# Redistribution of the gate-projection quarters over the delta steps, a split load of constants and parameters in the prologue, and removal of unused semaphores, helpers and a scratch memset

A Trainium2 kernel in raw Bass, reviewed for correctness before it was run.

## The reference

~~~python
import math
import jax, jax.numpy as jnp
from jax import lax
import numpy as np
D_MODEL = 1024
BATCH = 1
SEQ = 2048
DEPTH = 1
DEC_BATCH = 8
DEC_SEQ = 4
PAST_LEN = 8192
PAGE_SIZE = 128
N_META = 16
EPS = 1e-6
HEAD_DIM = 64
N_HEADS_A = D_MODEL // 2 // HEAD_DIM
N_KV_HEADS = N_HEADS_A // 4
GROUP = N_HEADS_A // N_KV_HEADS
WINDOW = 128
BLOCK = 128
ROPE_THETA = 10000.0
SWA_CACHE = min(WINDOW, PAST_LEN)
DK = 128
DV = 128
N_HEADS_B = D_MODEL // 2 // DV
CONV_W = 4
CHUNK = 64
D_FF = -(-8 * D_MODEL // (3 * 256)) * 256
Q_A = N_HEADS_A * HEAD_DIM
KV_A = N_KV_HEADS * HEAD_DIM
QK_B = N_HEADS_B * DK
V_B = N_HEADS_B * DV
CONV_DIM = 2 * QK_B + V_B
IN_SIZES = (Q_A, KV_A, KV_A, CONV_DIM, V_B, N_HEADS_B, N_HEADS_B, 2 * D_MODEL)
IN_DIM = sum(IN_SIZES)
kernel_name = 'hybrid_swa_sink_gated_deltanet_step'
def _rms_norm(x, w):
    xf = x.astype(jnp.float32)
    y = xf * lax.rsqrt(jnp.mean(xf * xf, axis=-1, keepdims=True) + EPS)
    return (y * w.astype(jnp.float32)).astype(x.dtype)
def _gated_rms_norm(o, z, w):
    of = o.astype(jnp.float32)
    y = of * lax.rsqrt(jnp.mean(of * of, axis=-1, keepdims=True) + EPS) * w.astype(jnp.float32)
    return (y * jax.nn.silu(z.astype(jnp.float32))).astype(z.dtype)
def _l2norm(x):
    return x * lax.rsqrt(jnp.sum(x * x, axis=-1, keepdims=True) + EPS)
def _rope(x, pos):
    half = HEAD_DIM // 2
    inv = ROPE_THETA ** (-jnp.arange(half, dtype=jnp.float32) / half)
    ang = pos.astype(jnp.float32)[:, None] * inv[None, :]
    cos = jnp.cos(ang)[None, :, None, :]
    sin = jnp.sin(ang)[None, :, None, :]
    xf = x.astype(jnp.float32)
    x1, x2 = xf[..., :half], xf[..., half:]
    return jnp.concatenate([x1 * cos - x2 * sin, x2 * cos + x1 * sin], axis=-1).astype(x.dtype)
def _sink_softmax(s, sinks, mask):
    sk = sinks.astype(jnp.float32).reshape(N_KV_HEADS, GROUP, 1, 1)
    s = jnp.where(mask, s, -jnp.inf)
    m = jnp.maximum(jnp.max(s, axis=-1, keepdims=True), sk)
    p = jnp.exp(s - m)
    return p / (jnp.sum(p, axis=-1, keepdims=True) + jnp.exp(sk - m))
def _swa_prompt(q, k, v, sinks):
    B, T = q.shape[:2]
    nb = -(-T // BLOCK)
    pad = ((0, 0), (0, nb * BLOCK - T), (0, 0), (0, 0))
    qb = jnp.pad(q, pad).reshape(B, nb, BLOCK, N_KV_HEADS, GROUP, HEAD_DIM)
    kb = jnp.pad(k, pad).reshape(B, nb, BLOCK, N_KV_HEADS, HEAD_DIM)
    vb = jnp.pad(v, pad).reshape(B, nb, BLOCK, N_KV_HEADS, HEAD_DIM)
    def band(x):
        prev = jnp.concatenate([jnp.zeros_like(x[:, :1]), x[:, :-1]], axis=1)
        return jnp.concatenate([prev, x], axis=2)
    kband, vband = band(kb), band(vb)
    qi = jnp.arange(BLOCK)[:, None]
    kj = jnp.arange(2 * BLOCK)[None, :]
    rel = qi + BLOCK - kj
    in_win = (rel >= 0) & (rel <= WINDOW)
    first = jnp.arange(nb)[:, None, None] == 0
    mask = in_win[None] & ~(first & (kj < BLOCK)[None])
    s = jnp.einsum('bnqkgd,bnskd->bnkgqs', qb, kband, preferred_element_type=jnp.float32) * (HEAD_DIM ** -0.5)
    p = _sink_softmax(s, sinks, mask[None, :, None, None])
    o = jnp.einsum('bnkgqs,bnskd->bnqkgd', p.astype(v.dtype), vband)
    return o.reshape(B, nb * BLOCK, Q_A)[:, :T]
def _swa_sample(q, k, v, k_past, v_past, sinks):
    B, L = q.shape[:2]
    kc = jnp.concatenate([k_past.astype(k.dtype), k], axis=1)
    vc = jnp.concatenate([v_past.astype(v.dtype), v], axis=1)
    qg = q.reshape(B, L, N_KV_HEADS, GROUP, HEAD_DIM)
    qi = jnp.arange(L)[:, None]
    kj = jnp.arange(SWA_CACHE + L)[None, :]
    rel = qi + SWA_CACHE - kj
    mask = (rel >= 0) & (rel <= WINDOW)
    s = jnp.einsum('bqkgd,bskd->bkgqs', qg, kc, preferred_element_type=jnp.float32) * (HEAD_DIM ** -0.5)
    p = _sink_softmax(s, sinks, mask)
    o = jnp.einsum('bkgqs,bskd->bqkgd', p.astype(v.dtype), vc).reshape(B, L, Q_A)
    return o, kc[:, -SWA_CACHE:], vc[:, -SWA_CACHE:]
def _short_conv(u, past, w):
    T = u.shape[1]
    up = jnp.concatenate([past.astype(u.dtype), u], axis=1)
    y = up[:, 0:T] * w[0]
    for i in range(1, CONV_W):
        y = y + up[:, i:i + T] * w[i]
    return jax.nn.silu(y), up[:, T:]
def _gated_delta_chunk(S, q, k, v, g, beta):
    L = q.shape[2]
    gc = jnp.cumsum(g, axis=-1)
    incl = jnp.tril(jnp.ones((L, L), dtype=bool))
    strict = jnp.tril(jnp.ones((L, L), dtype=bool), -1)
    diff = gc[..., :, None] - gc[..., None, :]
    decay = jnp.where(incl, jnp.exp(jnp.where(incl, diff, 0.0)), 0.0)
    kk = jnp.einsum('bhid,bhjd->bhij', k, k)
    a_mat = jnp.where(strict, beta[..., :, None] * decay * kk, 0.0) + jnp.eye(L, dtype=jnp.float32)
    eg = jnp.exp(gc)
    rhs = beta[..., None] * (v - eg[..., None] * jnp.einsum('bhid,bhde->bhie', k, S))
    u = lax.linalg.triangular_solve(a_mat, rhs, left_side=True, lower=True, unit_diagonal=True)
    qk = jnp.einsum('bhid,bhjd->bhij', q, k) * decay
    o = eg[..., None] * jnp.einsum('bhid,bhde->bhie', q, S) + jnp.einsum('bhij,bhje->bhie', qk, u)
    w_last = jnp.exp(gc[..., -1:] - gc)
    S_new = jnp.exp(gc[..., -1])[..., None, None] * S + jnp.einsum('bhjd,bhj,bhje->bhde', k, w_last, u)
    return S_new, o
def _delta_prompt(S0, q, k, v, g, beta):
    m = N_META
    S, o_meta = _gated_delta_chunk(S0, q[:, :, :m], k[:, :, :m], v[:, :, :m], g[:, :, :m], beta[:, :, :m])
    def to_chunks(x):
        x = x[:, :, m:]
        B, H, T = x.shape[:3]
        x = x.reshape((B, H, T // CHUNK, CHUNK) + x.shape[3:])
        return jnp.moveaxis(x, 2, 0)
    xs = (to_chunks(q), to_chunks(k), to_chunks(v), to_chunks(g), to_chunks(beta))
    S, o = lax.scan(lambda c, t: _gated_delta_chunk(c, *t), S, xs)
    o = jnp.moveaxis(o, 0, 2)
    o = o.reshape(o.shape[0], o.shape[1], -1, DV)
    return S, jnp.concatenate([o_meta, o], axis=2)
def _layer(h, pos, k_past, v_past, s0, conv_past, w, prompt):
    (norm_mix, w_in, conv_w, a_log, dt_bias, sinks, gdn_norm,
     w_oa, w_ob, w_out, norm_ffn, w_gate, w_up, w_down) = w
    B, T, _ = h.shape
    xn = _rms_norm(h, norm_mix)
    split_idx = np.cumsum(IN_SIZES)[:-1].tolist()
    qa, ka, va, qkv_b, z, a, b, gate_logits = jnp.split(xn @ w_in, split_idx, axis=-1)
    qa = _rope(qa.reshape(B, T, N_HEADS_A, HEAD_DIM), pos)
    ka = _rope(ka.reshape(B, T, N_KV_HEADS, HEAD_DIM), pos)
    va = va.reshape(B, T, N_KV_HEADS, HEAD_DIM)
    if prompt:
        oa = _swa_prompt(qa, ka, va, sinks)
        k_state, v_state = ka[:, -SWA_CACHE:], va[:, -SWA_CACHE:]
    else:
        oa, k_state, v_state = _swa_sample(qa, ka, va, k_past, v_past, sinks)
    cb, conv_state = _short_conv(qkv_b, conv_past, conv_w)
    qb, kb, vb = jnp.split(cb, [QK_B, 2 * QK_B], axis=-1)
    def heads(x, d):
        return jnp.swapaxes(x.reshape(B, T, N_HEADS_B, d), 1, 2).astype(jnp.float32)
    qb = _l2norm(heads(qb, DK)) * (DK ** -0.5)
    kb = _l2norm(heads(kb, DK))
    vb = heads(vb, DV)
    beta = jnp.swapaxes(jax.nn.sigmoid(b.astype(jnp.float32)), 1, 2)
    g = jnp.swapaxes(-jnp.exp(a_log.astype(jnp.float32))
                     * jax.nn.softplus(a.astype(jnp.float32) + dt_bias.astype(jnp.float32)), 1, 2)
    if prompt:
        s_new, ob = _delta_prompt(s0.astype(jnp.float32), qb, kb, vb, g, beta)
    else:
        s_new, ob = _gated_delta_chunk(s0.astype(jnp.float32), qb, kb, vb, g, beta)
    ob = jnp.swapaxes(ob, 1, 2).astype(h.dtype)
    ob = _gated_rms_norm(ob, z.reshape(B, T, N_HEADS_B, DV), gdn_norm).reshape(B, T, V_B)
    ga, gb = jnp.split(jax.nn.sigmoid(gate_logits), 2, axis=-1)
    h = h + (ga * (oa @ w_oa) + gb * (ob @ w_ob)) @ w_out
    hn = _rms_norm(h, norm_ffn)
    h = h + (jax.nn.silu(hn @ w_gate) * (hn @ w_up)) @ w_down
    return h, k_state, v_state, s_new.astype(h.dtype), conv_state
def setup_inputs(seed: int = 0) -> dict:
    key = jax.random.key(seed)
    ks = jax.random.split(key, 24)
    f32 = jnp.float32
    def nrm(k, shape, scale):
        return jax.random.normal(k, shape, f32) * scale
    dt = jnp.exp(jax.random.uniform(ks[11], (DEPTH, N_HEADS_B), f32, math.log(1e-3), math.log(1e-1)))
    return {
        'x_prompt': nrm(ks[0], (BATCH, SEQ, D_MODEL), 1.0),
        'x_sample': nrm(ks[1], (DEC_BATCH, DEC_SEQ, D_MODEL), 1.0),
        'cache_swa_k': nrm(ks[2], (DEPTH, DEC_BATCH, SWA_CACHE, N_KV_HEADS, HEAD_DIM), 1.0),
        'cache_swa_v': nrm(ks[3], (DEPTH, DEC_BATCH, SWA_CACHE, N_KV_HEADS, HEAD_DIM), 1.0),
        'state_delta': nrm(ks[4], (DEPTH, DEC_BATCH, N_HEADS_B, DK, DV), 0.1),
        'state_conv': nrm(ks[5], (DEPTH, DEC_BATCH, CONV_W - 1, CONV_DIM), 1.0),
        'meta_tokens': nrm(ks[6], (N_META, D_MODEL), 1.0),
        'norm_mix': 1.0 + nrm(ks[7], (DEPTH, D_MODEL), 0.02),
        'w_in': nrm(ks[8], (DEPTH, D_MODEL, IN_DIM), D_MODEL ** -0.5),
        'conv_w': nrm(ks[9], (DEPTH, CONV_W, CONV_DIM), CONV_W ** -0.5),
        'a_log': jnp.log(jax.random.uniform(ks[10], (DEPTH, N_HEADS_B), f32, 1.0, 16.0)),
        'dt_bias': dt + jnp.log(-jnp.expm1(-dt)),
        'sinks': nrm(ks[12], (DEPTH, N_HEADS_A), 0.5),
        'gdn_norm': 1.0 + nrm(ks[13], (DEPTH, DV), 0.02),
        'w_oa': nrm(ks[14], (DEPTH, Q_A, D_MODEL), Q_A ** -0.5),
        'w_ob': nrm(ks[15], (DEPTH, V_B, D_MODEL), V_B ** -0.5),
        'w_out': nrm(ks[16], (DEPTH, D_MODEL, D_MODEL), D_MODEL ** -0.5),
        'norm_ffn': 1.0 + nrm(ks[17], (DEPTH, D_MODEL), 0.02),
        'w_gate': nrm(ks[18], (DEPTH, D_MODEL, D_FF), D_MODEL ** -0.5),
        'w_up': nrm(ks[19], (DEPTH, D_MODEL, D_FF), D_MODEL ** -0.5),
        'w_down': nrm(ks[20], (DEPTH, D_FF, D_MODEL), D_FF ** -0.5),
        'norm_final': 1.0 + nrm(ks[21], (D_MODEL,), 0.02),
    }
def reference(x_prompt, x_sample, cache_swa_k, cache_swa_v, state_delta, state_conv,
              meta_tokens, norm_mix, w_in, conv_w, a_log, dt_bias, sinks, gdn_norm,
              w_oa, w_ob, w_out, norm_ffn, w_gate, w_up, w_down, norm_final):
    B = x_prompt.shape[0]
    meta = jnp.broadcast_to(meta_tokens.astype(x_prompt.dtype)[None], (B, N_META, D_MODEL))
    hp = jnp.concatenate([meta, x_prompt], axis=1)
    hs = x_sample
    pos_p = jnp.arange(hp.shape[1], dtype=jnp.int32)
    pos_s = PAST_LEN + jnp.arange(hs.shape[1], dtype=jnp.int32)
    kp_l, vp_l, sp_l, cp_l = [], [], [], []
    ks_l, vs_l, ss_l, cs_l = [], [], [], []
    for l in range(DEPTH):
        w = (norm_mix[l], w_in[l], conv_w[l], a_log[l], dt_bias[l], sinks[l], gdn_norm[l],
             w_oa[l], w_ob[l], w_out[l], norm_ffn[l], w_gate[l], w_up[l], w_down[l])
        s0_p = jnp.zeros((B, N_HEADS_B, DK, DV), jnp.float32)
        c0_p = jnp.zeros((B, CONV_W - 1, CONV_DIM), hp.dtype)
        hp, kp, vp, sp, cp = _layer(hp, pos_p, None, None, s0_p, c0_p, w, True)
        hs, kn, vn, sn, cn = _layer(hs, pos_s, cache_swa_k[l], cache_swa_v[l], state_delta[l], state_conv[l], w, False)
        kp_l.append(kp); vp_l.append(vp); sp_l.append(sp); cp_l.append(cp)
        ks_l.append(kn); vs_l.append(vn); ss_l.append(sn); cs_l.append(cn)
    y_prompt = _rms_norm(hp, norm_final)[:, N_META:]
    y_sample = _rms_norm(hs, norm_final)
    return (y_prompt, y_sample,
            jnp.stack(kp_l), jnp.stack(vp_l), jnp.stack(sp_l), jnp.stack(cp_l),
            jnp.stack(ks_l), jnp.stack(vs_l), jnp.stack(ss_l), jnp.stack(cs_l))
_drawn_inputs = setup_inputs
def setup_inputs(seed=0):
    import zlib
    import numpy as np
    out = dict(_drawn_inputs(seed))
    spreads = {}
    factors = {'sinks': 167.185, 'gdn_norm': 8.0, 'norm_ffn': 4.048, 'norm_final': 20.779}
    for name, (base, spread) in spreads.items():
        noise = np.random.default_rng([zlib.crc32(name.encode()), seed]).standard_normal(out[name].shape)
        drawn = base * np.exp(spread * noise) if base else spread * noise
        out[name] = __import__('jax').numpy.asarray(drawn.astype(out[name].dtype))
    for name, factor in factors.items():
        out[name] = (out[name] * factor).astype(out[name].dtype)
    return out
~~~

## The kernel before

This version passed the check below.

Parts that the change does not touch are left out, as marked.

~~~python
import numpy as np
import concourse.bass as bass
from concourse import mybir
F32, F32R = mybir.dt.float32, mybir.dt.float32r
ALU, ACT = mybir.AluOpType, mybir.ActivationFunctionType
AX = mybir.AxisListType
P = 128
DM, SEQ, DFF = 1024, 2048, 2816
NMETA, NB, NL = 16, 8, 4
NS = NMETA + NB * NL
NG, NT = 4, 4
GROWS = NT * P
W = NS + GROWS
KD = DM // P
HD, NHA, NKV, GQ = 64, 8, 2, 4
WIN = 128
NH = 4
CH = 64
KVAB = 2 * NKV * HD + 2 * NH
NCONV = 12
CW = 4
PAST = 8192
EPS = 1e-6
SCALE = HD ** -0.5
BIG = 1e30
FFC, FFK = 2, DFF // P // 2
LEVELS = (1, 2, 4, 8, 16, 32)
SLEVELS = (1, 2, 4, 8)
QUARTERS = (1, 2, 2, 0, 0, 1, 1, 1, 1, 1, 1, 0, 1, 1, 1, 1, 0, 1)
assert sum(QUARTERS) * NT == 64
IN_DELTA = dict(inputs=2, scores=(3, 8), exp=(5, 10), transposes=(6, 11), values=(7, 13))
IN_DELTA_S = dict(inputs=1, scores=(2, 6), exp=(3, 7), transposes=(4, 8), values=(5, 13))
SMALL_AT = 3
assert SMALL_AT + NHA < NCONV
IN_CONV = dict(inputs=4, scores=(5, 7), exp=(5, 7), transposes=(6, 8), values=(7, 9))
C_Q, C_CONV, C_Z, C_A, C_GATE = 0, 768, 2304, 2816, 2824
UNITS = ([("a1", i) for i in range(4)] + [("a2", i) for i in range(3)] + [("conv", j) for j in range(NCONV)]
         + [("gate", j) for j in range(16)] + [("z", j) for j in range(4)]
         + [(s, i) for i in range(4) for s in ("oa", "ob")]
         + [("out", i) for i in range(8)])
for _c in range(FFC):
    UNITS += [(s, _c * FFK + j) for j in range(FFK) for s in ("wg", "wu")]
    UNITS += [("down", _c * 12 + i) for i in range(12)]
UNIT_AT = {u: n for n, u in enumerate(UNITS)}
NU = len(UNITS)
RAW, HL, AHEAD = 2, 3, 2
PRE = 2
assert PRE == RAW == HL - 1 and NU % HL == 0 and NU % RAW == 1
CONST = {}
def const_columns():
    i = np.arange(P)[:, None]
    j = np.arange(P)[None, :]
    parts = [("ident", np.eye(P))]
    def chunked(tag, n, cid):
        same = cid[:, None] == cid[None, :]
        a, b = np.arange(n)[:, None], np.arange(n)[None, :]
# ... lines 57 to 84 left out
def rope_tables():
# ... lines 86 to 90 left out
    small = np.concatenate([rows(np.arange(NMETA)), rows(PAST + np.tile(np.arange(NL), NB))])
    main = rows(NMETA + np.arange(SEQ)).reshape(NG, NT, P, HD).transpose(0, 2, 1, 3)
    return np.ascontiguousarray(small), np.ascontiguousarray(main.reshape(NG, P, NT * HD))
PCOL = {}
# ... lines 95 to 97 left out
NPCOL = sum(w for _, w in PCOL.values())
def program(nc, d):
# ... lines 100 to 116 left out
    S = place("S", [P, NH, P])
# ... lines 118 to 188 left out
    o = r_c + (NT + 1) * DM * 4
    pre = [place(f"pre{s}", [P, CW - 1 + GROWS], F32, o + s * (GROWS + 8) * 4) for s in range(2)]; o += 2 * (GROWS + 8) * 4
    cy = [place(f"cy{s}", [P, W], F32, o + s * W * 4) for s in range(2)]; o += 2 * W * 4
    preM = [place(f"preM{s}", [P, CW - 1 + NMETA], F32, o + s * 96) for s in range(2)]; o += 192
    preS = [place(f"preS{s}", [P, NB, CW - 1 + NL], F32, o + s * 224) for s in range(2)]; o += 448
    sqc = place("sqc", [P, W], F32, o); o += W * 4
    assert o <= r_c + 2 * 8 * W * 4
    o = r_c
    q4 = {}
    for n in ("qn", "kn", "qe", "kb", "kw", "bv", "qT", "kTd", "qeT", "dA", "dT", "m0", "m1", "WT", "U0", "u"):
        q4[n] = place("d_" + n, [P, NH, P], F32, o); o += NH * P * 4
    X, Y, PT = (place(n, [P, NH, P], F32, r_c + i * NH * P * 4) for i, n in enumerate(("X", "Y", "PT")))
    kTS = place("kTS", [P, NS], F32, o)
    junk = place("junk", [P, P], F32, o + 512)
    qTt = place("qTt", [P, GQ, P], F32, o + 1024)
    qTs = place("qTs", [P, GQ, NS], F32, o + 1024)
    assert o + 1024 + GQ * P * 4 <= r_c + 2 * 8 * W * 4
    if at[0] > end:
        raise ValueError(f"SBUF is over by {at[0] - end}")
    bank = [nc.alloc_psum_tensor(f"bank{b}", [P, 512], F32) for b in range(8)]
    sems = {}
    def sem(name):
        if name not in sems:
            sems[name] = nc.alloc_semaphore(name)
        return sems[name]
    for n in range(RAW):
        sem(f"raw_in{n}")
    for n in """hi_done lo_done unit_started const_in x_in0 x_in1 x_in2 x_in3 x_inS rope_in conv_state_in hx_in hxS_in kv_out y_out end_out
        ahead_in0 ahead_in1 ahead_hi yS_out
        s_cache_in s_state_in s_mask_in v_meta_in nfin_in
        act_step dve_step pool_step pool_w pe_step
        sq_done rr_done xs_done xs_ps xh_done xl_done
        a_ps a_rd ab_rd beta_done rope_done
        conv_ps conv_rd conv_y conv_post tail_done zero_done
        attT_ps att_in sc_ps sc_done pexp_done pT_ps pT_rd0 pT_rd1 pv_ps oa_done e_done att_m
        nat_ps G_ps sq8_done rr8_done gsc_done arg_done dec_done scal_done natq_done
        bt_ps bt_rd kk_ps A_done QK_done X_done Y_ps Y_done m_done PT_ps PT_done D_ps DT_ps XY_done
        WU_ps WT_rd U_rd WS_ps u_done o_ps dS_ps S_done osq_done orr_done ob_done
        gate_ps gate_e gate_done
        z_ps z_silu obT_ps ob_lo oaT_ps oT_hi oT_lo prod_done
        mix_ps mixS_ps mix_rd mix_f mix_hi mix_lo state_out act_g dve_g gate_eS act_pre gsc_in ob_hi dve_S
        out_ps h_done
        ff_ps_g ff_ps_u sg_done hf_done hid_hi hid_lo down_ps h2_done
        sqc_done sum_ps gc_ps gc_in sums_in rs_done eg_done ysq_done yrr_done y_done S_start kwm_done masked_done""".split():
        sem(n)
    nums = sorted(s.num for s in sems.values())
    assert nums == list(range(nums[0], nums[-1] + 1))
    n_sems = len(sems)
    def c(name, n=None):
        a, w = CONST[name]
        return cm[:, a:a + (n or w)]
    def p(name, i=0, n=None):
        a, w = PCOL[name]
        return pr[:, a + i:a + i + (n or w - i)]
    def bc(ap, shape):
        return ap.unsqueeze(2).broadcast_to(shape)
    def bh(ap, shape):
        return ap.unsqueeze(1).broadcast_to(shape)
    def hd(ap, k=NH):
        return ap.rearrange("p (h e) -> p h e", h=k)
    n_of = lambda t: NS if t == "S" else P
    slot = lambda t: 0 if t == "S" else t + 1
    col = lambda t: 0 if t == "S" else NS + P * t
    NORM_A, NORM_B = (1, 3, 4), (5, 6, 7)
    def norm_square(act, t, k, src, junk_):
        n = n_of(t)
        act.activation(junk_[0:n, :], src, ACT.Square, accum_out=ss[0:n, k:k + 1]).then_inc(sem("sq_done"), 1)
    def norm_scale(dve, t, k, dst, src):
        n = n_of(t)
        dve.wait_ge(sem("rr_done"), k + 1)
        nc.vector.tensor_scalar(dst, src, rr[0:n, k:k + 1], None, ALU.mult).then_inc(sem("xs_done"), 1)
    def norm_transposes(pe, claim, t, k, q, src, banks):
        n = n_of(t)
        pe.wait_ge(sem("xs_done"), k + 1)
        for half in range(2):
            b = banks[(2 * q + half) % 3]
            claim(b, "xl_done", 4 * (2 * k + half + 1))
            for x in range(4):
                kk = 4 * half + x
                last = nc.tensor.transpose(bank[b][:, n * x:n * (x + 1)], src[0:n, P * kk:P * (kk + 1)], c("ident")[0:n, 0:n])
            last.then_inc(sem("xs_ps"), 1)
    def norm_hi(act, t, k, q, dst, w, banks):
        n = n_of(t)
        cs = slice(col(t), col(t) + n)
        for half in range(2):
            b = banks[(2 * q + half) % 3]
            act.wait_ge(sem("xs_ps"), 2 * k + half + 1)
            for x in range(4):
                kk = 4 * half + x
                act.activation(dst[0][:, kk, cs], bank[b][:, n * x:n * (x + 1)], ACT.Copy, scale=p(w, kk, 1)).then_inc(sem("xh_done"), 1)
    def norm_lo(dve, t, k, q, dst, w, banks):
        n = n_of(t)
        cs = slice(col(t), col(t) + n)
        for half in range(2):
            b = banks[(2 * q + half) % 3]
            dve.wait_ge(sem("xh_done"), 4 * (2 * k + half + 1))
            for x in range(4):
                kk = 4 * half + x
                nc.vector.scalar_tensor_tensor(dst[1][:, kk, cs], bank[b][:, n * x:n * (x + 1)], p(w, kk, 1),
                                               dst[0][:, kk, cs].bitcast(F32), ALU.mult, ALU.subtract).then_inc(sem("xl_done"), 1)
    def make_claim(pe):
        released = {}
# ... lines 291 to 295 left out
    def last_square(act, order):
        for q, t in enumerate(order):
            if q:
                act.wait_ge(sem("ysq_done"), q)
            n = n_of(t)
            act.activation(sqy[0:n, :], h[0:n, slot(t), :], ACT.Square, accum_out=ss[0:n, q:q + 1]).then_inc(sem("ysq_done"), 1)
    def last_root(pool, order):
        for q, t in enumerate(order):
            pool.wait_ge(sem("ysq_done"), q + 1)
            pool_root(pool, rr[0:n_of(t), q:q + 1], ss[0:n_of(t), q:q + 1], n_of(t), 1.0 / DM, 1).then_inc(sem("yrr_done"), 1)
    def last_scale(dve, order):
        dve.wait_ge(sem("nfin_in"), 16)
        for q, t in enumerate(order):
            n = n_of(t)
            dve.wait_ge(sem("yrr_done"), q + 1)
            nc.vector.scalar_tensor_tensor(yout[t][0:n, :], h[0:n, slot(t), :], rr[0:n, q:q + 1], nfin[0:n, :], ALU.mult,
                                           ALU.mult).then_inc(sem("y_done"), 1)
    pool_steps = [0]
    def pool_link(pool, ins):
        pool_steps[0] += 1
        ins.then_inc(sem("pool_step"), 1)
        pool.wait_ge(sem("pool_step"), pool_steps[0])
    def pool_root(pool, dst, src, n, mul, w):
        pool_link(pool, nc.gpsimd.tensor_scalar(dst, src, mul, EPS, ALU.mult, ALU.add))
        return nc.gpsimd.tensor_tensor(dst, dst, nhalf[0:n, 0:w], ALU.pow)
    def ahead_hi(act, n):
        act.wait_ge(sem(f"ahead_in{n}"), 16)
        act.copy(wh[n][:], raw[:, n, :]).then_inc(sem("ahead_hi"), 1)
    def ahead_lo(dve, n):
        dve.wait_ge(sem("ahead_hi"), n + 1)
        nc.vector.tensor_tensor(wl[n][:], raw[:, n, :], wh[n][:].bitcast(F32), ALU.subtract)
    def prologue():
        tiles = ["S"] + list(range(NT))
        with nc.Block() as block:
            @block.sync
            def _(sp):
                sp.dma_start(cm[:], d["consts"]).then_inc(sem("const_in"), 16)
                sp.dma_start(pr[:], d["params"]).then_inc(sem("const_in"), 16)
                sp.dma_start(xt0["S"][0:NMETA, :], d["meta_tokens"]).then_inc(sem("x_inS"), 16)
                sp.dma_start(xt0["S"][NMETA:NS, :], d["x_sample"]).then_inc(sem("x_inS"), 16)
                for t in range(NT):
                    sp.dma_start(xt0[t][:], d["x_prompt"][0, t]).then_inc(sem(f"x_in{t}"), 16)
                for n in range(PRE):
                    sp.dma_start(raw[:, n, :], d["wstream"][n]).then_inc(sem(f"ahead_in{n}"), 16)
            @block.tensor
            def _(pe):
                claim = make_claim(pe)
                pe.wait_ge(sem("const_in"), 32)
                for q, t in enumerate(tiles):
                    norm_transposes(pe, claim, t, q, q, xt0[t], NORM_B)
            @block.scalar
            def _(act):
                act.wait_ge(sem("const_in"), 32)
                act.activation(nal[:], p("alog"), ACT.Exp).then_inc(sem("act_step"), 1)
                for q, t in enumerate(tiles):
                    act.wait_ge(sem(f"x_in{t}"), 32 if t == "S" else 16)
                    if q:
                        act.wait_ge(sem("sq_done"), q)
                    norm_square(act, t, q, xt0[t][0:n_of(t), :], sqx0)
                    if q:
                        norm_hi(act, tiles[q - 1], q - 1, q - 1, xnT, "nmix", NORM_B)
                norm_hi(act, tiles[-1], NT, NT, xnT, "nmix", NORM_B)
                for n in range(PRE):
                    ahead_hi(act, n)
            @block.gpsimd
            def _(pool):
                pool_steps[0] = 0
                pool_link(pool, nc.gpsimd.memset(nhalf[:], -0.5))
                nc.gpsimd.memset(vn[:], 0.0)
                nc.gpsimd.memset(kT[:], 0.0)
                for q, t in enumerate(tiles):
                    n = n_of(t)
                    pool.wait_ge(sem("sq_done"), q + 1)
                    pool_root(pool, rr[0:n, q:q + 1], ss[0:n, q:q + 1], n, 1.0 / DM, 1).then_inc(sem("rr_done"), 1)
            @block.vector
            def _(dve):
                dve.wait_ge(sem("act_step"), 1)
                nc.vector.tensor_scalar(nal[:], nal[:], -1.0, None, ALU.mult)
                for q, t in enumerate(tiles):
                    norm_scale(dve, t, q, xt0[t][0:n_of(t), :], xt0[t][0:n_of(t), :])
# ... lines 376 to 380 left out
    def epilogue():
        with nc.Block() as block:
            @block.sync
            def _(sp):
                sp.dma_start(nfin[:], d["norm_final"]).then_inc(sem("nfin_in"), 16)
                sp.dma_start(d["dp_out"], S[:]).then_inc(sem("end_out"), 16)
                sp.dma_start(d["cp_out"], tail[:]).then_inc(sem("end_out"), 16)
                for t in range(NT):
                    sp.wait_ge(sem("y_done"), t + 1)
                    sp.dma_start(d["yp_out"][NG - 1, t], yout[t][:]).then_inc(sem("y_out"), 16)
                sp.wait_ge(sem("y_out"), 16 * NT)
                sp.wait_ge(sem("end_out"), 32)
            @block.scalar
            def _(act):
                last_square(act, range(NT))
            @block.gpsimd
            def _(pool):
                pool_steps[0] = 0
                last_root(pool, range(NT))
            @block.vector
            def _(dve):
                last_scale(dve, range(NT))
    def group(g, first):
        tiles = (["S"] if first else []) + list(range(NT))
        ix = {t: i for i, t in enumerate(tiles)}
        F = int(first)
        MAIN = slice(NS, W)
        SM = slice(0, NS)
        WA = W // 2 if first else GROWS
        CA = slice(W - WA, W)
        CB = slice(0, W - WA)
        live = slice(0, W) if first else MAIN
        tl = tiles[1:] + tiles[:1] if first else tiles
        nbs = [0, 1, 3, 4]
        LV = {t: (SLEVELS if t == "S" else LEVELS)[1:] for t in tiles}
        levels_before = lambda t: sum(len(LV[x]) for x in tiles[:ix[t]])
        spans = [(P, slice(1, NT + 1), "")] + ([(NS, slice(0, 1), "S")] if first else [])
        round_of = lambda t, gk: NHA * F + NKV * t + gk
        after = lambda t: 0 if t == "S" else t + 1 if t + 1 < NT else None
        B4K, B4G, B4S = 256, 384, 392
        with nc.Block() as block:
            @block.sync
            def _(sp):
                def weights(name, i):
                    while weights.n <= UNIT_AT[(name, i)]:
                        n = weights.n
                        if n >= PRE + RAW:
                            sp.wait_ge(sem("lo_done"), n - RAW - PRE + 1)
                        sp.dma_start(raw[:, n % RAW, :], d["wstream"][n]).then_inc(sem(f"raw_in{n % RAW}"), 16)
                        weights.n += 1
                weights.n = PRE
                weights("a1", 3)
                if first:
                    sp.dma_start(rope_t[0:NS, 0, :], d["rope_s"]).then_inc(sem("rope_in"), 16)
                    sp.dma_start(kcT[:], d["kcT"]).then_inc(sem("s_cache_in"), 16)
                    sp.dma_start(vc[:], d["vc"]).then_inc(sem("s_cache_in"), 16)
                    sp.dma_start(smask[:], d["smask"]).then_inc(sem("s_mask_in"), 16)
                    sp.dma_start(csin[:], d["csin"]).then_inc(sem("conv_state_in"), 16)
                    sp.dma_start(Sb[:], d["state_delta"]).then_inc(sem("s_state_in"), 16)
                sp.dma_start(rope_t[:, 1:, :], d["rope_m"][g].rearrange("p (t c) -> p t c", t=NT)).then_inc(sem("rope_in"), 16)
                if not first:
                    sp.dma_start(nfin[:], d["norm_final"]).then_inc(sem("nfin_in"), 16)
                    for t in range(NT):
                        weights("a2", max(t - 1, 0))
                        sp.wait_ge(sem("y_done"), t + 1)
                        sp.dma_start(d["yp_out"][g - 1, t], yout[t][:]).then_inc(sem("y_out"), 16)
                weights("conv", NCONV - 1)
                weights("gate", 3)
                if first:
                    sp.wait_ge(sem("tail_done"), NCONV)
                    sp.dma_start(d["cs_out"], csout[:]).then_inc(sem("kv_out"), 16)
                    sp.wait_ge(sem("a_rd"), 2 * len(tiles))
                    sp.dma_start(vn[P - NMETA:P, 1, :], qkv[0:NMETA, 0, 640:768]).then_inc(sem("v_meta_in"), 16)
                    sp.wait_ge(sem("rope_done"), 1)
                    for b in range(NB):
                        rows = slice(NMETA + NL * b, NMETA + NL * (b + 1))
                        sp.dma_start(d["ks_out"][b, WIN - NL:], qkv[rows, 0, 512:640]).then_inc(sem("kv_out"), 16)
                        sp.dma_start(d["vs_out"][b, WIN - NL:], qkv[rows, 0, 640:768]).then_inc(sem("kv_out"), 16)
                    sp.dma_start(d["ks_out"][:, 0:WIN - NL], d["kc"][:, NL:]).then_inc(sem("kv_out"), 16)
                    sp.dma_start(d["vs_out"][:, 0:WIN - NL], d["vcn"][:, NL:]).then_inc(sem("kv_out"), 16)
                    sp.wait_ge(sem("S_done"), 1)
                    sp.dma_start(d["ds_out"], Sb[:]).then_inc(sem("state_out"), 16)
                sp.wait_ge(sem("rope_done"), len(tiles))
                sp.dma_start(d["kp_out"], qkv[:, NT, 512:640]).then_inc(sem("kv_out"), 16)
                sp.dma_start(d["vp_out"], qkv[:, NT, 640:768]).then_inc(sem("kv_out"), 16)
                weights("out", 3)
                sp.wait_ge(sem("mix_rd"), 16)
                sp.dma_start(h[:, 1:, :], d["x_prompt"][g].rearrange("t p n -> p t n")).then_inc(sem("hx_in"), 16)
                if first:
                    sp.dma_start(h[0:NMETA, 0, :], d["meta_tokens"]).then_inc(sem("hxS_in"), 16)
                    sp.dma_start(h[NMETA:NS, 0, :], d["x_sample"]).then_inc(sem("hxS_in"), 16)
                weights("wu", 1)
                weights("down", 13)
                sp.wait_ge(sem("unit_started"), UNIT_AT[("down", 12)] + 1)
                for t in range(NT):
                    sp.dma_start(xt[t][:], d["x_prompt"][g + 1, t]).then_inc(sem(f"x_in{t}"), 16)
                    weights("down", 14 + t)
                if first:
                    sp.dma_start(nfin[:], d["norm_final"]).then_inc(sem("nfin_in"), 16)
                weights("down", 23)
                for n in (1, 0):
                    sp.wait_ge(sem("lo_done"), NU - PRE - n)
                    sp.dma_start(raw[:, n, :], d["wstream"][n]).then_inc(sem(f"ahead_in{n}"), 16)
                if first:
                    sp.wait_ge(sem("y_done"), 1)
                    sp.dma_start(d["ys_out"], yout["S"][NMETA:NS, :]).then_inc(sem("yS_out"), 16)
                    sp.wait_ge(sem("yS_out"), 16)
                else:
                    sp.wait_ge(sem("y_out"), 16 * NT)
                sp.wait_ge(sem("kv_out"), 16 * (2 + (2 * NB + 3 if first else 0)))
            @block.tensor
            def _(pe):
                claim = make_claim(pe)
                def unit(name, i):
                    n = UNIT_AT[(name, i)]
                    if n >= PRE:
                        pe.wait_ge(sem("lo_done"), n - PRE + 1)
                    state = [False]
                    def mm(*a, **k):
                        ins = nc.tensor.matmul(*a, **k)
                        if not state[0]:
                            ins.then_inc(sem("unit_started"), 1)
                            state[0] = True
                        return ins
# ... lines 505 to 706 left out
                def delta(t):
# ... lines 708 to 737 left out
                    for q, l in enumerate(LV[t]):
# ... lines 739 to 743 left out
                        M = q4[f"m{q % 2}"]
# ... lines 745 to 1225 left out
            def _(dve):
# ... lines 1227 to 1420 left out
                def delta_out(t):
                    i, n = ix[t], n_of(t)
                    dve.wait_ge(sem("orr_done"), i + 1)
                    dst = obS[:] if t == "S" else post[:, 0:NH, col(t):col(t) + P]
                    v_.tensor_tensor(dst, bank[5][0:n, :].rearrange("p (h e) -> p h e", h=NH), bc(rr[0:n, 8:12], [n, NH, P]), ALU.mult).then_inc(sem("ob_done"), 1)
                def delta(t):
                    i, n, s = ix[t], n_of(t), slot(t)
                    tag = "S" if t == "S" else ""
                    bt = beta[0:n, s, :]
                    dve.wait_ge(sem("G_ps"), i + 1)
                    if i:
                        dve.wait_ge(sem("S_done"), F + 2 * t)
                    row = bank[4][:, 0:NH * n].rearrange("p (h n) -> p h n", h=NH)
                    if t == "S":
                        step(v_.tensor_copy(egl[:, :, 0:1], row[:, :, NMETA - 1:NMETA]))
                        step(v_.tensor_copy(egl[:, :, 1:1 + NB], row[:, :, NMETA + NL - 1::NL]))
                    else:
                        step(v_.tensor_copy(egl[:, :, 0:2], row[:, :, CH - 1::CH]))
                    v_.tensor_tensor(q4["dA"][0:n, :, 0:n], row[0:n], bh(c("negA" + tag)[0:n, 0:n], [n, NH, n]), ALU.add).then_inc(sem("arg_done"), 1)
                    v_.tensor_tensor(q4["dT"][0:n, :, 0:n], row[0:n], bh(c("negT" + tag)[0:n, 0:n], [n, NH, n]), ALU.subtract).then_inc(sem("arg_done"), 1)
                    settle()
                    if i:
                        delta_out(tiles[i - 1])
                    beside(t, 0)
                    dve.wait_ge(sem("dec_done"), 9 * i + 5)
                    dve.wait_ge(sem("kk_ps"), 2 * i + 1)
                    for x in range(NH):
                        ins = v_.scalar_tensor_tensor(q4["dA"][0:n, x, 0:n], bank[1][0:n, n * x:n * (x + 1)], bt[:, x:x + 1],
                                                      q4["dA"][0:n, x, 0:n], ALU.mult, ALU.mult)
                        if x < NH - 1:
                            step(ins)
                    ins.then_inc(sem("A_done"), 1)
                    dve.wait_ge(sem("A_done"), i + 1)
                    settle()
                    dve.wait_ge(sem("bt_ps"), 3 * i + 2)
                    link(v_.tensor_tensor(X[0:n, :, 0:n], q4["dA"][0:n, :, 0:n], bh(c("lm1")[0:n, 0:n], [n, NH, n]), ALU.mult))
                    v_.tensor_tensor(X[0:n, :, 0:n], bh(c("ident")[0:n, 0:n], [n, NH, n]), X[0:n, :, 0:n], ALU.subtract).then_inc(sem("X_done"), 1)
                    dve.wait_ge(sem("kk_ps"), 2 * i + 2)
                    dve.wait_ge(sem("dec_done"), 9 * i + 9)
                    v_.tensor_tensor(q4["dT"][0:n, :, 0:n], bank[2][0:n, 0:NH * n].rearrange("p (h n) -> p h n", h=NH),
                                     q4["dT"][0:n, :, 0:n], ALU.mult).then_inc(sem("QK_done"), 1)
                    dve.wait_ge(sem("nat_ps"), 3 * i + 3)
                    scaled(t, ("kb", "kw", "bv"))
                    beside(t, 1)
                    beside(t, 2)
                    dve.wait_ge(sem("X_done"), i + 1)
                    lb = levels_before(t)
                    for q, l in enumerate(LV[t]):
                        beside(t, 3 + 2 * q)
                        dve.wait_ge(sem("DT_ps"), lb + q + 1)
                        if l != LV[t][-1]:
                            dve.wait_ge(sem("D_ps"), lb - i + q + 1)
                            step(v_.tensor_tensor(X[0:n, :, 0:n], X[0:n, :, 0:n], bank[6][0:n, 0:NH * n].rearrange("p (h n) -> p h n", h=NH), ALU.subtract))
                        dve.wait_ge(sem("Y_done"), i + 1)
                        v_.tensor_tensor(Y[0:n, :, 0:n], Y[0:n, :, 0:n], bank[3][0:n, 0:NH * n].rearrange("p (h n) -> p h n", h=NH), ALU.subtract).then_inc(sem("XY_done"), 1)
                        dve.wait_ge(sem("XY_done"), lb + q + 1)
                        settle()
                        beside(t, 4 + 2 * q)
                    beside(t, 13)
                    U0, u = q4["U0"], q4["u"]
                    if t == "S":
                        step(v_.memset(WTm[:], 0.0))
                        step(v_.memset(qeTm[:], 0.0))
                        settle()
                        dve.wait_ge(sem("WT_rd"), 1)
                        dve.wait_ge(sem("bt_rd"), 3)
                        for b in range(NB):
                            cs = slice(NMETA + NL * b, NMETA + NL * (b + 1))
                            step(v_.tensor_copy(WTm[:, :, b, cs], q4["WT"][:, :, cs]))
                            ins = v_.tensor_copy(qeTm[:, :, b, cs], q4["qeT"][:, :, cs])
                            if b < NB - 1:
                                step(ins)
                        ins.then_inc(sem("masked_done"), 1)
                        settle()
                        dve.wait_ge(sem("U_rd"), 1)
                        dve.wait_ge(sem("WS_ps"), 1)
                        v_.tensor_tensor(u[0:NS], U0[0:NS], bank[1][0:NS, :].rearrange("p (h e) -> p h e", h=NH), ALU.subtract).then_inc(sem("u_done"), 1)
                        delta_rows(0)
                        dve.wait_ge(sem("dec_done"), 1)
                        for b in range(NB + 1):
                            dve.wait_ge(sem("dS_ps"), b + 1)
                            src = bank[(3, 1)[b % 2]][:].rearrange("p (h e) -> p h e", h=NH)
                            if b == 0:
                                v_.tensor_copy(S[:], src).then_inc(sem("dve_S"), 1)
                            else:
                                for x in range(NH):
                                    ins = v_.scalar_tensor_tensor(Sb[:, b - 1, x, :], Sb[:, b - 1, x, :], egl[:, x, b:b + 1], src[:, x, :], ALU.mult, ALU.add)
                                    if x < NH - 1:
                                        step(ins)
                                ins.then_inc(sem("dve_S"), 1)
                        settle()
                        dve.wait_ge(sem("dve_S"), NB + 1)
                        v_.tensor_copy(st[:, 63:64], egl[:, 0, 0:1]).then_inc(sem("S_done"), 1)
                    else:
                        dve.wait_ge(sem("U_rd"), i + 1)
                        if t == 0 and not first:
                            step(v_.memset(st[:, 3:4], 0.0))
                        for k in range(P // CH):
                            e = 2 * t + k
                            rs = slice(CH * k, CH * (k + 1))
                            dve.wait_ge(sem("WS_ps"), F + e + 1)
                            v_.tensor_tensor(u[rs], U0[rs], bank[1][rs, :].rearrange("p (h e) -> p h e", h=NH), ALU.subtract).then_inc(sem("u_done"), 1)
                            if k == 1 and t + 1 < NT:
                                delta_rows(t + 1)
                            beside(t, 14 + 2 * k)
                            dve.wait_ge(sem("dS_ps"), (NB + 1) * F + e + 1)
                            dve.wait_ge(sem("o_ps"), F + e + 1)
                            for x in range(NH):
                                ins = v_.scalar_tensor_tensor(S[:, x, :], S[:, x, :], egl[:, x, k:k + 1], bank[3][:, P * x:P * (x + 1)], ALU.mult, ALU.add)
                                if x < NH - 1:
                                    step(ins)
                            ins.then_inc(sem("S_done"), 1)
                            settle()
                            dve.wait_ge(sem("S_done"), F + e + 1)
                            beside(t, 15 + 2 * k)
                delta_rows(tiles[0])
                for t in tiles:
                    delta(t)
                delta_out(NT - 1)
                settle()
                for j in range(NH):
                    lo_until("z", j)
                    dve.wait_ge(sem("oT_hi"), (1 + F) * (j + 1))
                    if first:
                        v_.tensor_tensor(oT[1][:, j, SM], bank[5][:, 0:NS], oT[0][:, j, SM].bitcast(F32), ALU.subtract).then_inc(sem("oT_lo"), 1)
                    v_.tensor_tensor(oT[1][:, j, MAIN], bank[(6, 7)[j % 2]][:], oT[0][:, j, MAIN].bitcast(F32), ALU.subtract).then_inc(sem("oT_lo"), 1)
                    dve.wait_ge(sem("z_silu"), j + 1)
                    dve.wait_ge(sem("obT_ps"), (1 + F) * (j + 1))
                    if j >= 1:
                        dve.wait_ge(sem("ob_hi"), j)
                        dve.wait_ge(sem("ob_lo"), j)
                    if first:
                        step(v_.scalar_tensor_tensor(prod[:, SM], bank[5][:, 0:NS], p("gdn"), sz[:, SM], ALU.mult, ALU.mult))
                    v_.scalar_tensor_tensor(prod[:, MAIN], bank[3 + j % 2][:], p("gdn"), sz[:, MAIN], ALU.mult, ALU.mult).then_inc(sem("prod_done"), 1)
                    dve.wait_ge(sem("ob_hi"), j + 1)
                    settle()
                    v_.tensor_tensor(oT[1][:, NH + j, live], prod[:, live], oT[0][:, NH + j, live].bitcast(F32), ALU.subtract).then_inc(sem("ob_lo"), 1)
                for i in range(4):
                    lo_until("oa", i)
                    lo_until("ob", i)
                    for x in range(2):
                        j = 2 * i + x
                        dve.wait_ge(sem("mix_ps"), 4 * i + 3 + x)
                        dve.wait_ge(sem("gate_done"), 2 * j + 2)
                        if first:
                            dve.wait_ge(sem("mixS_ps"), 4 * i + 3 + x)
                            step(v_.tensor_tensor(mixt[0][:, CB], bank[(2, 5)[x]][:, 0:WA], gate[:, j, CB], ALU.mult))
                            step(v_.tensor_tensor(mixt[1][:, CB], bank[(6, 7)[x]][:, 0:WA], gate[:, 8 + j, CB], ALU.mult))
                        v_.tensor_tensor(mixt[0][:, CA], bank[(0, 3)[x]][:, 0:WA], gate[:, j, CA], ALU.mult).then_inc(sem("mix_rd"), 1)
                        v_.tensor_tensor(mixt[1][:, CA], bank[(1, 4)[x]][:, 0:WA], gate[:, 8 + j, CA], ALU.mult).then_inc(sem("mix_rd"), 1)
                        dve.wait_ge(sem("mix_rd"), 2 * j + 2)
                        settle()
                        v_.tensor_tensor(mixt[2][:, live], mixt[0][:, live], mixt[1][:, live], ALU.add).then_inc(sem("mix_f"), 1)
                        dve.wait_ge(sem("mix_hi"), j + 1)
                        v_.tensor_tensor(mixT[1][:, j, live], mixt[2][:, live], mixT[0][:, j, live].bitcast(F32), ALU.subtract).then_inc(sem("mix_lo"), 1)
                def add_rows(ps, done, base_n, banks, c2):
                    for q, t in enumerate(tl):
# ... lines 1578 to 1582 left out
                for c2 in range(2):
                    for u in range(4):
                        lo_until("out", 4 * c2 + u)
                    if c2 == 0:
                        dve.wait_ge(sem("hx_in"), 16)
                        if first:
                            dve.wait_ge(sem("hxS_in"), 32)
                    add_rows("out_ps", "h_done", len(tl) * c2, ([0, 1, 3, 4], [5, 6, 7, 0])[c2], c2)
                for q, t in enumerate(tl):
                    n = n_of(t)
                    if q >= 2:
                        dve.wait_ge(sem("xs_ps"), 2 * (q - 1))
                    norm_scale(dve, t, q, hs[q % 2][0:n, :], h[0:n, slot(t), :])
                    if q >= 1:
                        norm_lo(dve, tl[q - 1], q - 1, q - 1, hnT, "nffn", NORM_A)
                norm_lo(dve, tl[-1], len(tl) - 1, len(tl) - 1, hnT, "nffn", NORM_A)
                dve.wait_ge(sem("kv_out"), 16 * (2 + (2 * NB + 3 if first else 0)))
                for cc in range(FFC):
                    for jj in range(FFK):
                        j = cc * FFK + jj
                        lo_until("wg", j)
                        lo_until("wu", j)
                        dve.wait_ge(sem("sg_done"), j + 1)
                        dve.wait_ge(sem("ff_ps_u"), (1 + F) * (j + 1))
                        if j >= 2:
                            dve.wait_ge(sem("hid_hi"), j - 1)
# ... lines 1609 to 1643 left out
def kernel(**inputs):
# ... lines 1645 to 1649 left out
    def load(name, x):
        x = np.ascontiguousarray(x)
        arrays["in_" + name] = x
        d[name] = nc.dram_tensor("in_" + name, x.shape, mybir.dt.from_np(x.dtype), kind="ExternalInput").ap()
    def store(name, shape):
        d[name] = nc.dram_tensor("out_" + name, shape, F32, kind="ExternalOutput").ap()
# ... lines 1656 to 1725 left out
~~~

## The change

The gate matmul quarters interleaved with the delta rule are placed at different `beside` steps, to fill the engines better while keeping sixteen quarters per tile. The prologue loads the parameters first, then the small activations and the identity columns, and leaves the remaining constants until last, so that the first norm starts sooner. Semaphores and helpers that nothing uses any more are dropped, as is a one-column memset in the delta loop.

~~~diff
--- before.py
+++ after.py
@@ -25,9 +25,9 @@
 BIG = 1e30
 FFC, FFK = 2, DFF // P // 2
 LEVELS = (1, 2, 4, 8, 16, 32)
 SLEVELS = (1, 2, 4, 8)
-QUARTERS = (1, 2, 2, 0, 0, 1, 1, 1, 1, 1, 1, 0, 1, 1, 1, 1, 0, 1)
+QUARTERS = (1, 2, 1, 1, 2, 1, 1, 1, 0, 0, 1, 0, 1, 0, 1, 1, 1, 1)
 assert sum(QUARTERS) * NT == 64
 IN_DELTA = dict(inputs=2, scores=(3, 8), exp=(5, 10), transposes=(6, 11), values=(7, 13))
 IN_DELTA_S = dict(inputs=1, scores=(2, 6), exp=(3, 7), transposes=(4, 8), values=(5, 13))
 SMALL_AT = 3
@@ -212,25 +212,18 @@
             sems[name] = nc.alloc_semaphore(name)
         return sems[name]
     for n in range(RAW):
         sem(f"raw_in{n}")
-    for n in """hi_done lo_done unit_started const_in x_in0 x_in1 x_in2 x_in3 x_inS rope_in conv_state_in hx_in hxS_in kv_out y_out end_out
-        ahead_in0 ahead_in1 ahead_hi yS_out
-        s_cache_in s_state_in s_mask_in v_meta_in nfin_in
-        act_step dve_step pool_step pool_w pe_step
-        sq_done rr_done xs_done xs_ps xh_done xl_done
-        a_ps a_rd ab_rd beta_done rope_done
-        conv_ps conv_rd conv_y conv_post tail_done zero_done
-        attT_ps att_in sc_ps sc_done pexp_done pT_ps pT_rd0 pT_rd1 pv_ps oa_done e_done att_m
-        nat_ps G_ps sq8_done rr8_done gsc_done arg_done dec_done scal_done natq_done
-        bt_ps bt_rd kk_ps A_done QK_done X_done Y_ps Y_done m_done PT_ps PT_done D_ps DT_ps XY_done
-        WU_ps WT_rd U_rd WS_ps u_done o_ps dS_ps S_done osq_done orr_done ob_done
-        gate_ps gate_e gate_done
-        z_ps z_silu obT_ps ob_lo oaT_ps oT_hi oT_lo prod_done
-        mix_ps mixS_ps mix_rd mix_f mix_hi mix_lo state_out act_g dve_g gate_eS act_pre gsc_in ob_hi dve_S
-        out_ps h_done
-        ff_ps_g ff_ps_u sg_done hf_done hid_hi hid_lo down_ps h2_done
-        sqc_done sum_ps gc_ps gc_in sums_in rs_done eg_done ysq_done yrr_done y_done S_start kwm_done masked_done""".split():
+    for n in """hi_done lo_done unit_started const_in param_in ident_in x_in0 x_in1 x_in2 x_in3 x_inS rope_in conv_state_in hx_in hxS_in
+        kv_out y_out end_out ahead_in0 ahead_in1 ahead_hi yS_out s_cache_in s_state_in s_mask_in v_meta_in
+        nfin_in act_step dve_step pool_step sq_done rr_done xs_done xs_ps xh_done xl_done a_ps a_rd ab_rd
+        beta_done rope_done conv_ps conv_rd conv_y conv_post tail_done attT_ps att_in sc_ps sc_done pexp_done
+        pT_ps pT_rd0 pT_rd1 pv_ps oa_done e_done att_m nat_ps G_ps arg_done dec_done natq_done bt_ps bt_rd kk_ps
+        A_done QK_done X_done Y_ps Y_done m_done PT_ps PT_done D_ps DT_ps XY_done WU_ps WT_rd U_rd WS_ps u_done
+        o_ps dS_ps S_done osq_done orr_done ob_done gate_ps gate_e gate_done z_ps z_silu obT_ps ob_lo oaT_ps
+        oT_hi oT_lo prod_done mix_ps mixS_ps mix_rd mix_f mix_hi mix_lo state_out act_g dve_g gate_eS act_pre
+        ob_hi dve_S out_ps h_done ff_ps_g ff_ps_u sg_done hf_done hid_hi hid_lo down_ps h2_done sqc_done sum_ps
+        gc_ps gc_in sums_in rs_done eg_done ysq_done yrr_done y_done kwm_done masked_done""".split():
         sem(n)
     nums = sorted(s.num for s in sems.values())
     assert nums == list(range(nums[0], nums[-1] + 1))
     n_sems = len(sems)
@@ -243,10 +236,8 @@
     def bc(ap, shape):
         return ap.unsqueeze(2).broadcast_to(shape)
     def bh(ap, shape):
         return ap.unsqueeze(1).broadcast_to(shape)
-    def hd(ap, k=NH):
-        return ap.rearrange("p (h e) -> p h e", h=k)
     n_of = lambda t: NS if t == "S" else P
     slot = lambda t: 0 if t == "S" else t + 1
     col = lambda t: 0 if t == "S" else NS + P * t
     NORM_A, NORM_B = (1, 3, 4), (5, 6, 7)
@@ -328,25 +319,27 @@
         tiles = ["S"] + list(range(NT))
         with nc.Block() as block:
             @block.sync
             def _(sp):
-                sp.dma_start(cm[:], d["consts"]).then_inc(sem("const_in"), 16)
-                sp.dma_start(pr[:], d["params"]).then_inc(sem("const_in"), 16)
+                sp.dma_start(pr[:], d["params"]).then_inc(sem("param_in"), 16)
                 sp.dma_start(xt0["S"][0:NMETA, :], d["meta_tokens"]).then_inc(sem("x_inS"), 16)
                 sp.dma_start(xt0["S"][NMETA:NS, :], d["x_sample"]).then_inc(sem("x_inS"), 16)
+                sp.dma_start(cm[:, 0:P], d["consts"][:, 0:P]).then_inc(sem("ident_in"), 16)
                 for t in range(NT):
                     sp.dma_start(xt0[t][:], d["x_prompt"][0, t]).then_inc(sem(f"x_in{t}"), 16)
                 for n in range(PRE):
                     sp.dma_start(raw[:, n, :], d["wstream"][n]).then_inc(sem(f"ahead_in{n}"), 16)
+                sp.dma_start(cm[:, P:], d["consts"][:, P:]).then_inc(sem("const_in"), 16)
+                sp.wait_ge(sem("const_in"), 16)
             @block.tensor
             def _(pe):
                 claim = make_claim(pe)
-                pe.wait_ge(sem("const_in"), 32)
+                pe.wait_ge(sem("ident_in"), 16)
                 for q, t in enumerate(tiles):
                     norm_transposes(pe, claim, t, q, q, xt0[t], NORM_B)
             @block.scalar
             def _(act):
-                act.wait_ge(sem("const_in"), 32)
+                act.wait_ge(sem("param_in"), 16)
                 act.activation(nal[:], p("alog"), ACT.Exp).then_inc(sem("act_step"), 1)
                 for q, t in enumerate(tiles):
                     act.wait_ge(sem(f"x_in{t}"), 32 if t == "S" else 16)
                     if q:
@@ -416,9 +409,9 @@
         levels_before = lambda t: sum(len(LV[x]) for x in tiles[:ix[t]])
         spans = [(P, slice(1, NT + 1), "")] + ([(NS, slice(0, 1), "S")] if first else [])
         round_of = lambda t, gk: NHA * F + NKV * t + gk
         after = lambda t: 0 if t == "S" else t + 1 if t + 1 < NT else None
-        B4K, B4G, B4S = 256, 384, 392
+        B4K, B4S = 256, 392
         with nc.Block() as block:
             @block.sync
             def _(sp):
                 def weights(name, i):
@@ -1512,10 +1505,8 @@
                         dve.wait_ge(sem("dve_S"), NB + 1)
                         v_.tensor_copy(st[:, 63:64], egl[:, 0, 0:1]).then_inc(sem("S_done"), 1)
                     else:
                         dve.wait_ge(sem("U_rd"), i + 1)
-                        if t == 0 and not first:
-                            step(v_.memset(st[:, 3:4], 0.0))
                         for k in range(P // CH):
                             e = 2 * t + k
                             rs = slice(CH * k, CH * (k + 1))
                             dve.wait_ge(sem("WS_ps"), F + e + 1)
~~~

## The check

The check is the build for the chip, then a run in the instruction-level simulator with its race detector on. The run must end, and the outputs must be finite and agree with the reference within bounds. The ways it can end:

A. it passes
B. a data race: two accesses to the same memory (SBUF, PSUM or DRAM) that nothing orders, a PSUM bank conflict among them
C. a semaphore race: a wait that different increments can meet, or an increment or clear that is not ordered with a wait and can change what the wait sees
D. deadlock or hang: instructions wait on each other for ever, whether the build finds the cycle, the simulator stops, or the run times out
E. NaN or inf turns up in an output or on the way
F. wrong values: finite, but they differ from the reference by more than the check allows
G. a read of memory that was never written or still holds another tile's data, or an access out of bounds
H. the build refuses the kernel: no space, an operand or instruction that the hardware rules do not allow, or a check of the builder such as low-precision accumulation
I. the chip stops the program with an error

## The review, before the run

**Constant and parameter loads.** `const_in` at 32 used to cover both `cm` and `pr`.

- PE reads only `c("ident")` in the prologue. `const_columns` lists "ident" first and it is `P` wide, so it is `cm[:, 0:P]`, and PE waits `ident_in` at 16.
- ACT reads `p("alog")` and `p(w, kk, 1)` after `param_in` at 16.
- DVE reads `pr` in `norm_lo`. It waits `act_step` first and `xh_done` before each use, and both increments follow ACT's wait on `param_in`.
- Pool reads neither tensor.
- The remainder, `cm[:, P:]`, is disjoint in columns from what PE reads meanwhile. SP waits `const_in` at 16 before leaving the block, so group 0 reads masks only after they have landed.
- Each of the three semaphores gets exactly one DMA of 16 and one wait of 16, so no wait can be met by a different transfer. The DMA page of the Trainium skill makes the full 16 the proof that data has landed, and each wait asks for it.

**Semaphore list.** Comparing the lists, `pool_w, pe_step, zero_done, sq8_done, rr8_done, gsc_done, scal_done, gsc_in, S_start` go and `param_in, ident_in` arrive.

- Every semaphore named in visible code is still listed.
- `sem()` would allocate a missing name late, after the contiguity assertion and `n_sems`. A hidden use would therefore escape any clear based on that count or trip a check. No visible line uses a removed name.
- `hd` and `B4G` have no visible use either. The code writes the rearrange out in full.

**Removed memset.** `st[:, 3:4]` was zeroed only for `t == 0 and not first`, so group 0 never had that zero from this line. That fits a leftover signal carrier, like the copy into `st[:, 63:64]`. Dropping one `step` should lower the increments and the settle target together. The following `u` subtraction still waits on `U_rd` and `WS_ps`.

**QUARTERS.** This deserves the least trust, because `beside` is not shown for any engine. Both tables have 18 entries, matching steps 0 to 17, and both sum to 16, so the assertion gives 64.

- Running totals before: 1, 3, 5, 5, 5, 6, 7, 8, 9, 10, 11, 11, 12, 13, 14, 15, 15, 16.
- Running totals after: 1, 3, 4, 5, 7, 8, 9, 10, 10, 10, 11, 11, 12, 12, 13, 14, 15, 16.
- Units ended at steps 2, 7, 12, 17 and now end at 2, 5, 12, 17.
- The next unit began at steps 2, 8, 13, 0 and now begins at 3, 6, 14, 0.

*Deadlock.* A new unit needs its weights' `lo_done` and presumably a free PSUM bank.

- The old table began a unit in the very step in which the previous one ended (step 2). The new one leaves a step boundary there.
- The 5 to 6 boundary falls at the same places in a level as the old 7 to 8: before the `DT_ps` wait, then after `XY_done`.
- The newly used steps 3, 4 and 16 resemble 5, 6 and 14, which already carried quarters.
- SP stops at `weights("gate", 3)` until `S_done` reaches 1 in the first group. Tile 0 uses exactly gates 0 to 3, so the new order asks for no unit earlier across tiles.

*PSUM.* Unit 3 now spans steps 6 to 12 and so covers attention transposes at 6 and values at 7, which formerly met unit 2. A shared bank could break an open accumulation group, since a first matmul clears the written bits of the whole bank on the quadrants it touches (the PSUM page of the Trainium skill). With a single gate bank the old table already exposed the same overlap. Only alternating gate banks, one of them shared with values, would fail. `make_claim` appears to track the release of each bank.

**Numerics and shapes.** Accumulation order within a unit is unchanged, all gate units are still produced, and no operand shape changes apart from two legal column slices of `consts`.

Chances: A 82%, B 4%, C 2%, D 5%, E 1%, F 2%, G 1%, H 2%, I 1%.

Forecast: A

## The result

The version passed the check.

## An earlier try

An earlier version of this change failed with a semaphore race:

~~~text
SemaphoreRace: SP (I-183) increments semaphore 105:const_in from 16 to 32 and is not ordered after Activation (I-243)'s wait for it >= 16, which can be met by SP (I-173) (incremented it to 16) and also by this update: on hardware the wait may pass after either.
~~~

From that version to this one:

~~~diff
--- before.py
+++ after.py
@@ -207,19 +207,19 @@
         raise ValueError(f"SBUF is over by {at[0] - end}")
     bank = [nc.alloc_psum_tensor(f"bank{b}", [P, 512], F32) for b in range(8)]
     sems = {}
     def sem(name):
         if name not in sems:
             sems[name] = nc.alloc_semaphore(name)
         return sems[name]
     for n in range(RAW):
         sem(f"raw_in{n}")
-    for n in """hi_done lo_done unit_started const_in ident_in x_in0 x_in1 x_in2 x_in3 x_inS rope_in conv_state_in hx_in hxS_in
+    for n in """hi_done lo_done unit_started const_in param_in ident_in x_in0 x_in1 x_in2 x_in3 x_inS rope_in conv_state_in hx_in hxS_in
         kv_out y_out end_out ahead_in0 ahead_in1 ahead_hi yS_out s_cache_in s_state_in s_mask_in v_meta_in
         nfin_in act_step dve_step pool_step sq_done rr_done xs_done xs_ps xh_done xl_done a_ps a_rd ab_rd
         beta_done rope_done conv_ps conv_rd conv_y conv_post tail_done attT_ps att_in sc_ps sc_done pexp_done
         pT_ps pT_rd0 pT_rd1 pv_ps oa_done e_done att_m nat_ps G_ps arg_done dec_done natq_done bt_ps bt_rd kk_ps
         A_done QK_done X_done Y_ps Y_done m_done PT_ps PT_done D_ps DT_ps XY_done WU_ps WT_rd U_rd WS_ps u_done
         o_ps dS_ps S_done osq_done orr_done ob_done gate_ps gate_e gate_done z_ps z_silu obT_ps ob_lo oaT_ps
         oT_hi oT_lo prod_done mix_ps mixS_ps mix_rd mix_f mix_hi mix_lo state_out act_g dve_g gate_eS act_pre
         ob_hi dve_S out_ps h_done ff_ps_g ff_ps_u sg_done hf_done hid_hi hid_lo down_ps h2_done sqc_done sum_ps
         gc_ps gc_in sums_in rs_done eg_done ysq_done yrr_done y_done kwm_done masked_done""".split():
@@ -314,37 +314,37 @@
         act.copy(wh[n][:], raw[:, n, :]).then_inc(sem("ahead_hi"), 1)
     def ahead_lo(dve, n):
         dve.wait_ge(sem("ahead_hi"), n + 1)
         nc.vector.tensor_tensor(wl[n][:], raw[:, n, :], wh[n][:].bitcast(F32), ALU.subtract)
     def prologue():
         tiles = ["S"] + list(range(NT))
         with nc.Block() as block:
             @block.sync
             def _(sp):
-                sp.dma_start(pr[:], d["params"]).then_inc(sem("const_in"), 16)
+                sp.dma_start(pr[:], d["params"]).then_inc(sem("param_in"), 16)
                 sp.dma_start(xt0["S"][0:NMETA, :], d["meta_tokens"]).then_inc(sem("x_inS"), 16)
                 sp.dma_start(xt0["S"][NMETA:NS, :], d["x_sample"]).then_inc(sem("x_inS"), 16)
                 sp.dma_start(cm[:, 0:P], d["consts"][:, 0:P]).then_inc(sem("ident_in"), 16)
                 for t in range(NT):
                     sp.dma_start(xt0[t][:], d["x_prompt"][0, t]).then_inc(sem(f"x_in{t}"), 16)
                 for n in range(PRE):
                     sp.dma_start(raw[:, n, :], d["wstream"][n]).then_inc(sem(f"ahead_in{n}"), 16)
                 sp.dma_start(cm[:, P:], d["consts"][:, P:]).then_inc(sem("const_in"), 16)
-                sp.wait_ge(sem("const_in"), 32)
+                sp.wait_ge(sem("const_in"), 16)
             @block.tensor
             def _(pe):
                 claim = make_claim(pe)
                 pe.wait_ge(sem("ident_in"), 16)
                 for q, t in enumerate(tiles):
                     norm_transposes(pe, claim, t, q, q, xt0[t], NORM_B)
             @block.scalar
             def _(act):
-                act.wait_ge(sem("const_in"), 16)
+                act.wait_ge(sem("param_in"), 16)
                 act.activation(nal[:], p("alog"), ACT.Exp).then_inc(sem("act_step"), 1)
                 for q, t in enumerate(tiles):
                     act.wait_ge(sem(f"x_in{t}"), 32 if t == "S" else 16)
                     if q:
                         act.wait_ge(sem("sq_done"), q)
                     norm_square(act, t, q, xt0[t][0:n_of(t), :], sqx0)
                     if q:
                         norm_hi(act, tiles[q - 1], q - 1, q - 1, xnT, "nmix", NORM_B)
                 norm_hi(act, tiles[-1], NT, NT, xnT, "nmix", NORM_B)
~~~

## Which parts matter

Each of these was run through the same check:

- the change without its part at lines 332 to 336 (from `sp.dma_start(cm[:], d["consts"]).then_inc(sem("const_in"), 16)`) of the kernel before: failed with a data race ("RaceCondition: Single-core race (core 0) / WRITE(cm_49) without proper synchronization with prior op WRITE(cm_49) that updates const_in to 16, but this WRITE only waited on const_in >= 0. Both are SDMA packets (numbered per (queue, engine) ring, over the whole run, in the order their producers registered them): prior is packets on HWDGE queue of SP (qSPDynamicHW) engines 0,1,2,3,4,5,6,7,8,9,10,11,12,13,14,15 (#0 on engine 0); current is packets on HWDGE queue of SP (qSPDynamicHW) engines 0,1,2,3,4,5,6,7,8,9,10,11,12,13,14,15 (#10 on engine 0): same ring ")
- the change without its part at lines 340 to 343 (from `@block.tensor`) of the kernel before: deadlocked ("DeadlockException: Deadlock detected! / simulate(): machine quiescent with 31 timeline(s) still parked — deadlock: /   core 0 I-186: parked on SemWait { wait: SyncWait { sync_type: semaphore, id: 105, ant_name: Some("const_in"), wait_mode: sem_ge_imm, wait_value: Some(32), wait_reg: None }, receive_overhead_ns: 12 }")
- the change without its part at lines 348 to 348 (from `act.wait_ge(sem("const_in"), 32)`) of the kernel before: deadlocked ("DeadlockException: Deadlock detected! / simulate(): machine quiescent with 62 timeline(s) still parked — deadlock: /   core 0 I-189: parked on DeviceAcquire { device: Engine { engine: PE, component: WAIT_STAGE }, role: OTHER, parts: DeviceParts { mask: 65535, mode: 0 } }")

## Why

**One semaphore per load.** The old prologue sent two DMAs, `cm[:]` and `pr[:]`, to `const_in`, and every printed waiter asked for 32, which only both together can give. The new one lets three consumers start at different times while nothing puts a later load after an earlier consumer's wait, so here each gets its own count.

- `pr` raises `param_in` by 16, and ACT waits `act.wait_ge(sem("param_in"), 16)`.
- `cm[:, 0:P]` raises `ident_in` by 16, and PE waits `pe.wait_ge(sem("ident_in"), 16)`.
- `cm[:, P:]` raises `const_in` by 16, and SP waits `sp.wait_ge(sem("const_in"), 16)`.

Each semaphore has one DMA of 16, so each wait can be met by one transfer only.

**The earlier try decides this.** There `pr` and `cm[:, P:]` shared `const_in`, ACT waited for 16 and SP for 32. The value 16 was meant to be `pr`, but the later DMA adds to the same count and nothing put it after ACT's wait. The detector said that wait "can be met by SP (I-173) (incremented it to 16) and also by this update". The DMA page of the Trainium skill gives the reason: DMAs in flight are not ordered in completion, and a semaphore shared between two can fill from the later one. A separate `param_in` removed it.

**Counts against waits.** `const_in` now stops at 16.

- With lines 340 to 343 left out, PE keeps the old `pe.wait_ge(sem("const_in"), 32)`, the only printed wait on `const_in` for 32 in this variant. The tool showed an instruction parked on `const_in` with wait value 32. Whether or not the late load was also taken out with this part, 32 is out of reach.
- With line 348 left out, ACT keeps `act.wait_ge(sem("const_in"), 32)` as its first instruction. In code order it stands before the Exp that raises `act_step` and before every square that raises `sq_done`. DVE waits `act_step`, Pool waits `sq_done`, and PE's transposes wait `xs_done`, which DVE raises. So these engines wait for ACT, and ACT waits for a count nobody gives. The line printed by the tool names the PE wait stage, which is downstream of the cause.

**The two pieces of `cm` must be disjoint.** `cm[:, 0:P]` and `cm[:, P:]` share no column, and the const table puts "ident" first with width `P`. PE may therefore read the identity while the rest lands. With lines 332 to 336 left out, the full `cm[:]` load came back beside the late `cm[:, P:]`. The detector reported two writes of `cm_49` with no wait between them. Packets #0 and #10 fit the first and the eleventh DMA of the list, and both are on the same ring: queue order did not count as ordering.

**Other readers.** DVE reads `pr` in `norm_lo` after `xh_done`, and ACT raises that only after its `param_in` wait. The later masks of `cm` are covered by SP's wait at the end of its prologue stream. No printed line of `group` waits for `const_in`, so this relies on the block boundary. Leaving out that SP wait alone was not run.

**QUARTERS.** Both tables sum to 16, as `assert sum(QUARTERS) * NT == 64` requires, so the new table still names sixteen quarters for each of the `NT` tiles. The full check passed with the new placement.

**Not settled.** The code behind `beside` is left out, so what keeps the gate bank free at the new steps cannot be quoted, and no run isolates the table. Nor does a run isolate the removed `st[:, 3:4]` memset, the removed semaphore names, `hd` or `B4G`. The pass shows only that nothing in this check needed them.

## On a chip

The pass does not show that the new load order or quarter placement saves time on a chip; no timing is printed. The readers of `pr` and of the identity columns are held back by full counts of 16, each on a semaphore that one transfer raises; the readers of the masks depend on SP's wait and the block boundary.

## The review in hindsight

The forecast was right. The step that decided it was "Each of the three semaphores gets exactly one DMA of 16 and one wait of 16, so no wait can be met by a different transfer." The earlier try failed on exactly the opposite of that sentence. The check that `cm[:, P:]` is "disjoint in columns from what PE reads meanwhile" fits the pass. The run in which overlapping loads of `cm` raced shows two writes that collide; it does not test PE's read.

The review called QUARTERS the place of least trust and gave C only 2%. Every failure shown belongs to another version and came from the prologue: a shared semaphore, overlapping loads, or a wait left at 32. No failure shown touches the quarter table. None of this contradicts the ranking for the version under review. Distrust of hidden `beside` code was reasonable, and the prologue had been closed by quoted lines first.

The statement that group 0 reads the masks only after SP's wait leans on the block boundary, which it mentions only as "before leaving the block". The pass agrees with that, but no printed line proves it.

## What to carry to other kernels

When a load is split so that consumers can start at different times, give each piece its own semaphore: a shared count with a partial threshold can be met by the wrong DMA. Then recount every wait on the old semaphore, because a threshold above what the semaphore now reaches never fires and can stop engines far from the cause. Check that the pieces cover disjoint bytes, since two DMA writes of the same bytes on one queue are not ordered by their place in it.
